# A change to a kernel

A Trainium2 kernel in raw Bass. Each change is traced through the code before it is run; then its result is given, and at the end why.

## The inputs

From the reference program:

~~~python
D_MODEL = 1024
BATCH = 1
SEQ = 256
DEPTH = 2
CHUNK = 64
N_A = DEPTH // 2
N_B = DEPTH - N_A
EPS = 1e-6
POOL_WINDOWS = (2, 4, 8, 16)
N_POOL = len(POOL_WINDOWS)
POOL_GD = D_MODEL // N_POOL
N_HEADS = 8
QK_NOPE = 128
QK_ROPE = 64
V_DIM = 128
Q_RANK = 384
KV_RANK = 256
ROPE_THETA = 10000.0
ATTN_SCALE = 1.0 / math.sqrt(QK_NOPE + QK_ROPE)
Q_BLOCK = 128
N_GROUPS = 4
EXPERTS_PER_GROUP = 8
N_EXPERTS = N_GROUPS * EXPERTS_PER_GROUP
TOP_K = 2
D_EXPERT = 512
ROW_BLOCK = 256
RMS_EPS = 1e-6
D_FF = 2816
DA_HEADS = 4
DA_HEAD_DIM = 64
DA_V_DIM = 2 * DA_HEAD_DIM
DA_WIDTH = DA_HEADS * DA_V_DIM
ML_HEADS = 4
ML_QK_DIM = 64
ML_V_DIM = 128
ML_WIDTH = ML_HEADS * ML_V_DIM
ML_CONV = 4
ML_QK_COLS = 2 * ML_HEADS * ML_QK_DIM
MIX_WIDTH = DA_WIDTH + ML_WIDTH
COLS = (DA_HEADS * 2 * DA_HEAD_DIM, DA_HEADS * 2 * DA_HEAD_DIM, DA_WIDTH,
        ML_QK_COLS, ML_WIDTH, ML_WIDTH, 2 * ML_HEADS)
SPLIT_IDX = tuple(int(s) for s in np.cumsum(COLS)[:-1])
def setup_inputs(seed=0):
    out = dict(first_inputs(seed))
    for name, value in second_inputs(seed + 1).items():
        if name != "x":
            out[name + "_2"] = value
    return out
def setup_inputs(seed=0):
    import zlib
    import numpy as np
    out = dict(_drawn_inputs(seed))
    spreads = {}
    factors = {'kv_norm': 5.195, 'q_norm': 8.0, 'router_group_b': 5.728, 'ml_conv_b_2': 7.256}
    for name, (base, spread) in spreads.items():
        noise = np.random.default_rng([zlib.crc32(name.encode()), seed]).standard_normal(out[name].shape)
        drawn = base * np.exp(spread * noise) if base else spread * noise
        out[name] = __import__('jax').numpy.asarray(drawn.astype(out[name].dtype))
    for name, factor in factors.items():
        out[name] = (out[name] * factor).astype(out[name].dtype)
    return out
~~~

## The kernel

This version passes the check below. Parts that the changes do not touch are left out, as marked.

~~~python
import math
from contextlib import ExitStack
import numpy as np
import concourse.bass as bass
from concourse import mybir
F32 = mybir.dt.float32
F32R = mybir.dt.float32r
U32 = mybir.dt.uint32
ALU = mybir.AluOpType
ACT = mybir.ActivationFunctionType
AX = mybir.AxisListType
EPS = 1e-6
# ... lines 13 to 53 left out
class Own:
    def __init__(self, sem):
        self.sem, self.n = sem, 0
    def up(self):
        self.n += 1
        return self.sem
# ... lines 60 to 111 left out
    return 0.8 - 0.6 * math.exp(-0.3 * l)
def end_unit(stage):
    return min([u for u in UNIT.values() if u > UNIT[stage]] + [UNITS])
def build(nc, W):
    with ExitStack() as ctx:
        top = [(nc.sbuf_base + 63) // 64 * 64]
        place = {}
        def sb(name, shape, dt=F32, at=None):
            size = int(np.prod(shape[1:])) * 4
            off = top[0] if at is None else at
            if at is None:
                place[name] = off
                top[0] = (off + size + 31) // 32 * 32
            return nc.alloc_sbuf_tensor_at(name, shape, dt, offset=off)
        def sem(name):
            return ctx.enter_context(nc.semaphore(name))
        RING = sb("RING", [128, HOME, SLOT])
        X = sb("X", [128, 2, 1024])
        XS = sb("XS", [128, 2, 1024])
        HT = sb("HT", [128, 8, 256])
        CS = sb("CS", [128, NCST])
        VE = sb("VE", [128, NVEC])
        RB = sb("RB", [128, 3, 1024])
        RR = sb("RR", [128, 72])
        JK = sb("JK", [128, 1024])
        SM = sb("SM", [128, 512])
        MH = sb("MH", [128, 16])
        WK = sb("WK", [128, 13440])
        IX = sb("IX", [128, 32], U32)
        FLAG = sb("FLAG", [128, 2], U32)
        SPLIT = sb("SPLIT", [128, HOME, 2, 2048], F32R, at=place["RING"])
        HTH = sb("HTH", [128, 2, 8, 128], F32R, at=place["HT"])
        HTL = sb("HTL", [128, 2, 8, 128], F32R, at=place["XS"])
        WR = sb("WR", [128, 13440], F32R, at=place["WK"])
        HFH = sb("HFH", [128, 22, 256], F32R, at=place["WK"])
        HFL = sb("HFL", [128, 22, 256], F32R, at=place["WK"] + 22 * 1024)
        GWH = sb("GWH", [128, 64], F32R)
        GWL = sb("GWL", [128, 64], F32R)
        PS = ctx.enter_context(nc.psum_tensor("PS", [128, 8, 512], F32))
        s_x_in = [sem("s_x_in0"), sem("s_x_in1")]
        s_ve, s_cs = sem("s_ve"), sem("s_cs")
        s_first, s_row, s_lam_in = sem("s_first"), [sem("s_row0"), sem("s_row1")], [sem("s_lam_in0"), sem("s_lam_in1")]
        s_slot = [sem(f"s_slot{i}") for i in range(NS)]
        s_out = sem("s_out")
        s_v, s_p = sem("s_v"), sem("s_p")
        s_sq, s_rs, s_xsa, s_xsd, s_x = (sem(n) for n in ("s_sq", "s_rs", "s_xsa", "s_xsd", "s_x"))
        s_mh = sem("s_mh")
        s_psq, s_prs, s_pt = sem("s_psq"), sem("s_prs"), sem("s_pt")
        s_tp, s_hth, s_htl = sem("s_tp"), sem("s_hth"), sem("s_htl")
        s_hi, s_lo, s_unit = sem("s_hi"), sem("s_lo"), sem("s_unit")
        s_pg, s_pht, s_po = sem("s_pg"), sem("s_pht"), sem("s_po")
        (s_hd, s_hc, s_lg, s_lt, s_lb, s_nm, s_sg, s_dd, s_ee, s_pick, s_cnt, s_most, s_S, s_G, s_flag) = (
            sem(n) for n in ("s_hd", "s_hc", "s_lg", "s_lt", "s_lb", "s_nm", "s_sg", "s_dd", "s_ee", "s_pick", "s_cnt",
                             "s_most", "s_S", "s_G", "s_flag"))
# ... lines 166 to 171 stand in the diff
            sem(n) for n in ("s_kh", "s_kl", "s_lsq", "s_lrs", "s_latv", "s_lata", "s_latp", "s_mo"))
        (s_tq, s_sw, s_qr, s_sc, s_pm, s_mx, s_ex, s_pw, s_pt3, s_ptc, s_pv, s_oh, s_ol) = (
            sem(n) for n in ("s_tq", "s_sw", "s_qr", "s_sc", "s_pm", "s_mx", "s_ex", "s_pw", "s_pt3", "s_ptc", "s_pv", "s_oh",
                             "s_ol"))
        s_ev, s_gs, s_hv, s_hfh, s_hfl, s_half = (sem(n) for n in ("s_ev", "s_gs", "s_hv", "s_hfh", "s_hfl", "s_half"))
        (s_r0, s_gr, s_vr, s_vt, s_gv, s_gx, s_gp, s_gwh, s_gwl, s_mq, s_mc, s_dv, s_mrc, s_mp1, s_mw, s_yd0, s_ysq, s_yrs, s_ydn,
         s_yt, s_qkc, s_mv1, s_cov, s_cos, s_mvc, s_so, s_unc, s_mdm, s_mmin, s_mxe, s_mqk, s_mem, s_mce,
         s_ms, s_ym, s_nsq, s_nrs, s_ymn) = (
            sem(n) for n in ("s_r0", "s_gr", "s_vr", "s_vt", "s_gv", "s_gx", "s_gp", "s_gwh", "s_gwl", "s_mq", "s_mc", "s_dv", "s_mrc", "s_mp1", "s_mw", "s_yd0",
                             "s_ysq", "s_yrs", "s_ydn", "s_yt", "s_qkc", "s_mv1", "s_cov", "s_cos", "s_mvc", "s_so", "s_unc",
                             "s_mdm", "s_mmin", "s_mxe", "s_mqk", "s_mem", "s_mce", "s_ms", "s_ym", "s_nsq", "s_nrs", "s_ymn"))
        slabs = slabs_of(W)
        RINGS = ring_of()
        def cs(name, p=128):
            o, w = CST[name]
            return CS[0:p, o:o + w]
        def ve(name):
            o, w = VEC[name]
            return VE[:, o:o + w]
        def row_of(name):
            o, w = ROWS[name]
            return W["rows"][0:1, o:o + w].to_broadcast([128, w])
        def slot_view(s):
            return RING[:, s, :] if s < HOME else WK[:, 13440 - SLOT:13440]
        def slab(name):
            return slot_view(RINGS[name][0])
        def landed(name):
            return s_slot[RINGS[name][0]], RINGS[name][1]
        def freed(name):
            if name == "pm":
                return s_pg, 8
            if name == "pool_w":
                return s_po, 8
            if name[0] == "gate":
                return s_gate, 32 * name[1] + name[2] + 1
            if name[0] == "up":
                return s_up, 32 * name[1] + name[2] + 1
            if name[0] == "down":
                return s_dn, 33 * name[1] + name[2] + name[3] + 1
            return s_unit, name[1] + 1
        def turn_base(stage):
            return {"moe0": 0, "mla": 4, "moe1": 8}[stage] if stage in ("moe0", "mla", "moe1") else 12 + 8 * SECOND.index(stage)
        mo = Area()
        w = [0]
        def al(n, of=None):
            w[0] += n
            assert w[0] <= 13440, w[0]
            return (WK if of is None else of)[:, w[0] - n:w[0]]
        mo.S = al(2048).rearrange("p (b n) -> p b n", b=2)
        mo.G = al(2048).rearrange("p (b n) -> p b n", b=2)
        mo.XE = al(2048).rearrange("p (k c n) -> p k c n", k=2, c=8)
        mo.GT = al(512).rearrange("p (k n) -> p k n", k=2)
        mo.HG = al(512).rearrange("p (k n) -> p k n", k=4)
        mo.HE = al(256).rearrange("p (k n) -> p k n", k=2)
        mo.Y = al(1024)
        mo.L = al(72).rearrange("p (b n) -> p b n", b=2)
        mo.G8, mo.M8, mo.V8, mo.E8 = (al(16).rearrange("p (b n) -> p b n", b=2) for _ in range(4))
        mo.T4 = al(64).rearrange("p (b g e) -> p b g e", b=2, g=4)
        mo.OH = al(8).rearrange("p (b n) -> p b n", b=2)
        mo.IG = al(2)
        mo.IE = al(4).rearrange("p (b n) -> p b n", b=2)
        mo.NM, mo.SG, mo.GP, mo.DD, mo.EE, mo.W1, mo.W2 = (al(2) for _ in range(7))
        mo.A1, mo.A2, mo.A, mo.GM, mo.PO = (al(64).rearrange("p (b n) -> p b n", b=2) for _ in range(5))
        assert w[0] <= 13440 - SLOT, w[0]
        mo.LT = SM[0:36, 256:512]
        mo.GO = SM[:, 128:192].rearrange("p (b n) -> p b n", b=2)
        mo.BUF = [WK[:, 6144 * k:6144 * k + 6144] for k in range(2)]
        mo.HFO = WK[:, 12288:12800].rearrange("p (f n) -> p f n", f=2)
        mo.GS = JK[:, 0:512].rearrange("p (f n) -> p f n", f=2)
# ... lines 241 to 309 left out
        def overflow_loads(sp, l):
            sp.wait_ge(s_cb, 32 * l + 32)
            sp.wait_ge(s_ya, 8 * l + 8)
# ... lines 313 to 355 left out
        def pool_program(po):
            own = Own(s_p)
            def inverse_rms(out, ss, n, after, times, done):
                q = times ** -2.0
                po.wait_ge(*after)
                po.tensor_scalar(out, ss, q / n, q * EPS, ALU.mult, ALU.add).then_inc(own.up(), 1)
                po.wait_ge(own.sem, own.n)
# ... lines 363 to 438 left out
        def pe_moe(pe, l):
# ... lines 440 to 457 left out
            pe.matmul(PS[:, 5, 32:64], cs("ones"), mo.A[:, 0, :], start=True, stop=False)
            pe.matmul(PS[:, 5, 32:64], cs("tri"), mo.A[:, 1, :], start=False, stop=True).then_inc(s_cnt, 1)
            pe.matmul(PS[:, 6, 0:32], cs("ones"), mo.A[:, 0, :], start=True, stop=False)
            pe.matmul(PS[:, 6, 0:32], cs("ones"), mo.A[:, 1, :], start=False, stop=True).then_inc(s_most, 1)
            def gather(g):
                pe.wait_ge(s_S, 4 * l + (2 if g == 0 else 4))
                for r in range(2):
                    if r == 0 and g:
                        pe.wait_ge(s_xe, 16 * l + 2 * g - 1)
                    if r == 1 and g:
                        pe.wait_ge(s_he, 32 * l + 4 * g - 1)
                    for c in range(4):
                        for b in range(2):
                            t = pe.matmul(PS[:, 2 + r, c * 128:c * 128 + 128],
                                          XS[:, b, (4 * r + c) * 128:(4 * r + c) * 128 + 128],
                                          mo.S[:, b, g * 128:g * 128 + 128], start=b == 0, stop=b == 1)
                    t.then_inc(s_ga, 1)
            def gate_rows(g):
                pe.wait_ge(s_xe, 16 * l + 2 * g + 2)
                pe.wait_ge(s_G, 4 * l + (2 if g == 0 else 4))
                pe.transpose(PS[:, 3, 0:128], mo.G[:, 0, g * 128:g * 128 + 128], ident)
                pe.transpose(PS[:, 3, 128:256], mo.G[:, 1, g * 128:g * 128 + 128], ident).then_inc(s_grt, 1)
            def gate_up(e):
                g, i = divmod(e, 4)
                pb = e % 2
                if e >= 2:
                    pe.wait_ge(s_hg, 32 * l + e - 1)
                for z, name in enumerate(("gate", "up")):
                    pe.wait_ge(*landed((name, l, e)))
                    v = slab((name, l, e)).rearrange("p (c n) -> p c n", c=8)
                    for c in range(8):
                        if z == 0 and i == 0 and c % 4 == 0:
                            pe.wait_ge(s_xe, 16 * l + 2 * g + c // 4 + 1)
                        for q in range(4):
                            t = pe.matmul(PS[32 * q:32 * q + 32, pb, z * 128:z * 128 + 128],
                                          mo.XE[:, g % 2, c, 32 * i:32 * i + 32], v[:, c, 128 * q:128 * q + 128],
                                          start=c == 0, stop=c == 7)
                    t.then_inc(s_up if z else s_gate, 1)
            def down(e):
                g, i = divmod(e, 4)
                pb = e % 2
                pe.wait_ge(s_hg, 32 * l + e + 1)
                if i == 0:
                    pe.wait_ge(s_gt, 8 * l + g + 1)
                if e % 4 == 3 and e < 31:
                    pe.wait_ge(s_xe, 16 * l + 2 * g + 4)
                    pe.wait_ge(s_gt, 8 * l + g + 2)
                if e:
                    pe.wait_ge(s_he, 32 * l + e)
                pe.transpose(PS[:, 3, 0:128], mo.HG[:, 2 + pb, :], ident).then_inc(s_ht, 1)
                pe.wait_ge(s_he, 32 * l + e + 1)
                if i == 0 and g:
                    pe.wait_ge(s_ya, 8 * l + g)
                    pe.wait_ge(s_yd, 8 * l + g)
                m = 4 if e < 31 else 2
# ... lines 513 to 523 stand in the diff
                    pe.wait_ge(s_flag, l + 1)
# ... lines 525 to 537 stand in the diff
                    if e % 4 == 0:
                        gather(e // 4)
                    gate_up(e)
                    if e % 4 == 0:
                        gate_rows(e // 4)
                if e:
                    down(e - 1)
                    if (e - 1) % 4 == 0 and e > 1:
                        combine((e - 1) // 4 - 1)
            combine(7)
# ... lines 548 to 553 stand in the diff
            return s_cx, 30 * l + (4 * g + 2 * b + h + 1 if g < 7 else 29 + b)
        def pe_overflow(pe, l):
            pe.wait_ge(s_gt, 8 * l + 8)
            pe.wait_ge(s_ya, 8 * l + 8)
            pe.wait_ge(s_x, 2 * (1 + 2 * l) + 2)
            for i in range(64):
                e, hf = divmod(i, 2)
                k = i % 2
                wg, wu, wd = (mo.BUF[k][:, 2048 * z:2048 * z + 2048] for z in range(3))
                pe.wait_ge(o_ld[l][k], 48 * (i // 2 + 1))
                views = [z.rearrange("p (c n) -> p c n", c=8) for z in (wg, wu)]
                dv = wd.rearrange("p (c n) -> p c n", c=2)
                for f in range(2):
                    if i:
                        pe.wait_ge(o_hf[l], 2 * i + f - 1)
                    for z in range(2):
                        for c in range(8):
                            t = pe.matmul(PS[:, f, z * 256:z * 256 + 256], views[z][:, c, f * 128:f * 128 + 128],
                                          HT[:, c, :], start=c == 0, stop=c == 7)
                    t.then_inc(o_up[l], 1)
                pe.wait_ge(o_hf[l], 2 * i + 2)
                if e and hf == 0:
                    pe.wait_ge(o_x[l], 2 * e)
                for f in range(2):
                    for b in range(2):
                        for h in range(2):
                            t = pe.matmul(PS[:, 4 + 2 * b + h, :], mo.HFO[:, f, b * 128:b * 128 + 128],
                                          dv[:, f, h * 512:h * 512 + 512], start=f == 0 and hf == 0,
                                          stop=f == 1 and hf == 1)
                t.then_inc(o_dn[l], 1)
            pe.wait_ge(o_silu[l], 128)
            pe.wait_ge(o_x[l], 64)
        def pe_mla(pe):
            n, ident = 2, CS[0:128, 0:128]
            for b in range(2):
                xs_done(pe, n)(b)
                for c in range(8):
                    t = pe.transpose(PS[:, c // 2, (c % 2) * 256 + b * 128:(c % 2) * 256 + b * 128 + 128], xs_chunk(b, c),
                                     ident)
                    if b and c % 2:
                        t.then_inc(s_tp, 1)
            hi, lo = unit_pair(0)
            pe.wait_ge(s_lo, 1)
            for b in range(2):
                for c in range(8):
                    if b == 0:
                        pe.wait_ge(s_kl, 4 * (c // 2) + c % 2 + 1)
                    t = three(pe, PS[:, 4, b * 256:b * 256 + 256],
                              (ml.HKH[:, c, b * 128:b * 128 + 128], ml.HKL[:, c, b * 128:b * 128 + 128]),
                              (hi[:, c, :], lo[:, c, :]), c == 0, c == 7)
            t.then_inc(s_unit, 1)
            hi, lo = unit_pair(1)
            pe.wait_ge(s_lo, 2)
            for c in range(8):
                t = three(pe, PS[:, 5, 0:256], (hi[:, c, :], lo[:, c, :]), (ml.HKH[:, c, :], ml.HKL[:, c, :]), c == 0, c == 7)
# ... lines 609 to 688 left out
            def scores(h):
# ... lines 690 to 694 left out
                elif h == 0:
# ... lines 696 to 773 left out
        def pe_rows(pe, stage, b):
            j, u0 = SECOND.index(stage), UNIT[stage]
            for i in range(4):
# ... lines 777 to 788 left out
                elif i % 2:
# ... lines 790 to 792 left out
        def pe_ffn(pe, stage, after):
# ... lines 794 to 803 left out
            for fp in range(2, 11):
                for z in range(2):
# ... lines 806 to 808 left out
                    for fq in range(2):
# ... lines 810 to 820 left out
                        elif z:
# ... lines 822 to 1051 left out
        def scalar_program(ac):
# ... lines 1053 to 1060 left out
            def hi(u):
                ac.wait_ge(*landed(("unit", u)))
                ac.activation(unit_part(u, 0), loaded(u), ACT.Copy).then_inc(s_hi, 1)
# ... lines 1064 to 1068 left out
            def norm(n, b):
# ... lines 1070 to 1072 left out
                ac.activation(XS[:, b, 0:512], X[:, b, 0:512], ACT.Copy, scale=SM[:, 2 + b:3 + b]).then_inc(s_xsa, 1)
            def halves(stage, b):
                base, gain = turn_base(stage) + 4 * b, ve(f"ng{stage[3]}{dict(ffn0=0, mix=2, ffn1=4)[stage[0:3] + stage[4:]]}")
                for c in range(8):
                    if c % 2 == 0:
                        ac.wait_ge(s_tp, base + c // 2 + 1)
                    ac.activation(HTH[:, b, c, :], PS[:, 4 + c // 2, (c % 2) * 128:(c % 2) * 128 + 128], ACT.Copy,
# ... lines 1080 to 1099 left out
                halves(stage, 1)
            def next_rows(stage):
                l, k = int(stage[3]), post_place(stage)[0]
                j = SECOND.index(stage)
                if stage == "ffn00":
                    ac.wait_ge(s_x, 2)
                else:
                    before = {"mix0": None, "ffn01": None, "ffn10": "ffn00", "mix1": "mix0", "ffn11": "ffn01"}[stage]
                    if before:
                        ac.wait_ge(s_pt, 2 * SECOND.index(before) + 2)
                    elif stage == "mix0":
                        ac.wait_ge(s_x, 10)
                    else:
                        ac.wait_ge(s_x, 2)
                ac.dma_start(RB[:, k, :], row_of(post_place(stage)[1])).then_inc(s_row[j % 2], 16)
                if stage[:3] == "mix":
                    if l:
                        ac.wait_ge(s_gv, 1)
                    else:
                        ac.wait_ge(s_lb, 2)
                    ac.dma_start(mx.LR, row_of(f"lam{l}")).then_inc(s_lam_in[l], 16)
            def moe(l):
                n = 1 + 2 * l
                base = turn_base(f"moe{l}")
                gain = ve(f"ffn{l}")
                for b in range(2):
                    norm(n, b)
                if l == 0:
                    ac.wait_ge(s_ve, 16)
                    ac.wait_ge(s_cs, 16)
                for j in (1, 3):
                    ac.wait_ge(s_tp, base + j + 1)
                    for c in (2 * j, 2 * j + 1):
                        ac.activation(HT[:, c, :], PS[:, j, (c % 2) * 256:(c % 2) * 256 + 256], ACT.Copy,
                                      scale=gain[:, c:c + 1]).then_inc(s_hc, 1)
                ac.wait_ge(s_nm, l + 1)
                for b in range(2):
                    ac.activation(SM[:, 16 + 4 * b:20 + 4 * b], mo.L[:, b, 0:4], ACT.Exp, bias=mo.NM[:, b:b + 1],
                                  accum_out=mo.SG[:, b:b + 1]).then_inc(s_sg, 1)
                ac.wait_ge(s_dd, l + 1)
                ac.activation(mo.EE, mo.DD, ACT.Exp).then_inc(s_ee, 1)
                ac.wait_ge(s_mh, 1)
                ac.activation(SM[0:1, 200 + l:201 + l], MH[0:1, 0:1], ACT.Silu)
                for e in range(33):
                    if e < 32:
                        g, pb = e // 4, e % 2
                        ac.wait_ge(s_up, 32 * l + e + 1)
                        if e >= 2:
                            ac.wait_ge(s_hg, 32 * l + e - 1)
                        ac.activation(mo.HG[:, pb, :], PS[:, pb, 0:128], ACT.Silu).then_inc(s_silu, 1)
                        if e % 4 == 0:
                            ac.wait_ge(s_grt, 8 * l + g + 1)
                            if g >= 2:
                                ac.wait_ge(s_cb, 32 * l + 4 * (g - 2) + 4)
# ... lines 1154 to 1165 stand in the diff
                    ac.wait_ge(s_cb, 32 * l + 32)
                    ac.wait_ge(s_x, 2 * n + 2)
                    for i in range(64):
                        for f in range(2):
                            ac.wait_ge(o_up[l], 2 * i + f + 1)
                            if i:
                                ac.wait_ge(o_hf[l], 2 * i + f - 1)
                            ac.activation(mo.GS[:, f, :], PS[:, f, 0:256], ACT.Silu).then_inc(o_silu[l], 1)
                    ac.wait_ge(o_dn[l], 64)
                    ac.wait_ge(o_x[l], 64)
            def mla():
                n, base = 2, turn_base("mla")
                for u in range(3):
                    hi(u)
                for b in range(2):
                    norm(n, b)
                for j in range(4):
                    ac.wait_ge(s_tp, base + j + 1)
                    chunk = [(c, PS[:, j, (c % 2) * 256:(c % 2) * 256 + 256]) for c in (2 * j, 2 * j + 1)]
                    for gain, dst in ((ve("kv_in"), ml.HKH), (ve("attn"), HTH)):
                        for c, o in chunk:
                            if dst is HTH:
                                ac.activation(HTH[:, :, c, :], pair(o), ACT.Copy, scale=gain[:, c:c + 1]).then_inc(s_kh, 1)
                            else:
                                ac.activation(dst[:, c, :], o, ACT.Copy, scale=gain[:, c:c + 1]).then_inc(s_kh, 1)
                hi(3)
                hi(4)
                ac.wait_ge(s_unit, 1)
                for b in range(2):
                    square(PS[:, 4, b * 256:b * 256 + 256], SM[:, 8 + b:9 + b], (s_lsq, b + 1))
                ac.wait_ge(s_unit, 2)
                ac.activation(ml.TQ[:, 0, :], PS[:, 5, 0:256], ACT.Copy).then_inc(s_lata, 1)
                hi(5)
                ac.wait_ge(s_latp, 2)
                for c in range(2):
                    ac.activation(ml.CKH[:, c, :], PS[:, 0, 256 * c:256 * c + 256], ACT.Copy,
                                  scale=ve("kv_norm")[:, c:c + 1]).then_inc(s_lata, 1)
                hi(6)
                ac.wait_ge(s_unit, 4)
                for b in range(2):
                    square(PS[:, 6 + b, 0:384], SM[:, 10 + b:11 + b], (s_lsq, b + 3))
                ac.wait_ge(s_latp, 6)
                for c in range(3):
                    ac.activation(ml.CQH[:, c, :], PS[:, 1 + c // 2, (c % 2) * 256:(c % 2) * 256 + 256], ACT.Copy,
                                  scale=ve("q_norm")[:, c:c + 1]).then_inc(s_lata, 1)
                hi(7)
                for b in range(2):
                    for hf in range(2):
                        i = 2 * b + hf
                        ac.wait_ge(*((s_latp, 7 + i) if i < 3 else (s_unit, 6)))
                        ac.activation(ml.V[:, b, hf * 512:hf * 512 + 512], PS[:, 4 + i, :], ACT.Copy).then_inc(s_lata, 1)
                def q_nope(q):
                    for z in range(2):
                        h = 4 * q + 2 * z
                        ac.wait_ge(*((s_unit, 7 + 2 * q) if z else (s_latp, 10 + 2 * q)))
                        ac.activation(ml.QN[:, h:h + 2, :], PS[:, 4 + z, :].rearrange("p (h n) -> p h n", h=2),
                                      ACT.Copy).then_inc(s_lata, 1)
                def q_rope(r):
# ... lines 1224 to 1227 left out
                    elif r == 0:
                        ac.wait_ge(s_latv, 3)
                    ac.activation(ml.TQ[:, k, :], PS[:, 6 + k, 0:256], ACT.Copy).then_inc(s_tq, 1)
# ... lines 1231 to 1237 left out
                def turn(h):
# ... lines 1239 to 1241 left out
                    ac.activation(ml.PT[:, h % 2, :], PS[:, 2, 0:384], ACT.Copy).then_inc(s_ptc, 1)
                def values(h):
                    ac.wait_ge(s_pv, h + 1)
                    ac.activation(HTH[:, :, h, :], pair(PS[:, 3, 0:256]), ACT.Copy).then_inc(s_oh, 1)
# ... lines 1246 to 1267 left out
            def ffn(stage):
# ... lines 1269 to 1277 left out
                for b in range(2):
                    ac.wait_ge(s_vt, 2 * i + b + 1)
                    ac.activation(HFH[:, 0:4, b * 128:b * 128 + 128], PS[:, 2 * b, :].rearrange("p (f n) -> p f n", f=4),
                                  ACT.Copy).then_inc(s_hfh, 1)
                def gated(f):
# ... lines 1283 to 1288 left out
                    ac.activation(HFH[:, f, :], ff.VV[:, f % 2, :], ACT.Copy).then_inc(s_hfh, 1)
# ... lines 1290 to 1300 left out
            def mix(stage):
                l, j = int(stage[3]), SECOND.index(stage)
                u0 = UNIT[stage]
                def head(i):
# ... lines 1305 to 1307 left out
                    ac.activation(mx.TQ[:, i % 2, :], PS[:, HEAD_BANK[i % 4], 0:256], ACT.Copy).then_inc(s_tq, 1)
                def column(h):
                    ac.wait_ge(*((s_unit, u0 + 5 + h // 2) if h % 2 else (s_mc, 2 * l + h // 2 + 1)))
                    ac.activation(mx.QK[:, h, 3:259], PS[:, HEAD_BANK[h], 0:256], ACT.Copy).then_inc(s_qkc, 1)
# ... lines 1312 to 1319 left out
                def probs(h):
# ... lines 1321 to 1323 left out
                    for i, (a, z) in enumerate(((0, 128), (128, 384))):
                        ac.activation(mx.P[:, h % 2, 1, a:z], mx.P[:, h % 2, 1, a:z], ACT.Copy,
                                      scale=s[:, 2 + i:3 + i]).then_inc(s_mp1, 1)
                def weights(h):
# ... lines 1328 to 1330 left out
                    ac.activation(mx.AT[:, h % 2, :], PS[:, 7, 0:384], ACT.Copy).then_inc(s_ptc, 1)
                def outs(h):
                    ac.wait_ge(s_pv, 8 + 4 * l + h + 1)
                    ac.activation(mx.YD[:, :, h * 128:h * 128 + 128], pair(PS[:, 4, 0:256]), ACT.Copy).then_inc(s_yd0, 1)
# ... lines 1335 to 1338 left out
                def turned(c, bank):
                    if c % 2 == 0:
                        ac.wait_ge(s_yt, 4 * l + {4: 1, 6: 2, 0: 3, 2: 4}[c])
                    ac.activation(HTH[:, :, c, :], pair(PS[:, bank, (c % 2) * 256:(c % 2) * 256 + 256]), ACT.Copy,
# ... lines 1343 to 1351 left out
                ac.activation(GWH[:, :], ve(f"gw{l}"), ACT.Copy).then_inc(s_gwh, 1)
                for b in range(2):
                    ac.wait_ge(*((s_unit, u0 + 2) if b else (s_r0, 2 * j + 1)))
                    ac.activation(mx.DV[:, b, :], PS[:, 2 * b, :], ACT.Copy).then_inc(s_dv, 1)
                    hi(u0 + 5 + 2 * b)
                    ac.wait_ge(*((s_unit, u0 + 4) if b else (s_r0, 2 * j + 2)))
                    ac.activation(mx.MV[:, b, :, 0:128], PS[:, 2 * b + 1, :].rearrange("p (h n) -> p h n", h=4),
                                  ACT.Copy).then_inc(s_mvc, 1)
# ... lines 1360 to 1444 left out
        def vector_program(dv):
            own = Own(s_v)
            def settle():
                dv.wait_ge(own.sem, own.n)
# ... lines 1449 to 1463 left out
            def post(stage, b):
# ... lines 1465 to 1471 left out
                dv.tensor_tensor(X[:, b, :], X[:, b, :], XS[:, b, :], ALU.add).then_inc(s_x, 1)
# ... lines 1473 to 1487 left out
            def pool():
# ... lines 1489 to 1494 left out
                for g in range(4):
# ... lines 1496 to 1499 left out
                    if g == 2:
# ... lines 1501 to 1504 left out
                        dv.tensor_tensor(X[:, 0, :], X[:, 0, :], RB[:, 0, :], ALU.add).then_inc(own.up(), 1)
                dv.wait_ge(s_xsa, 2)
                dv.tensor_tensor(X[:, 1, :], X[:, 1, :], RB[:, 0, :], ALU.add).then_inc(own.up(), 1)
                dv.wait_ge(s_po, 8)
                for b in range(2):
# ... lines 1510 to 1513 left out
                    dv.tensor_tensor(X[:, b, :], X[:, b, :], j, ALU.add).then_inc(s_x, 1)
            def route(l):
# ... lines 1516 to 1521 left out
                dv.tensor_tensor(mo.L, PS[:, 4, 0:72].rearrange("p (b n) -> p b n", b=2),
                                 RR[:, 36 * l:36 * l + 36].unsqueeze(1).to_broadcast([128, 2, 36]),
                                 ALU.add).then_inc(own.up(), 1)
# ... lines 1525 to 1543 left out
                for b in range(2):
                    dv.tensor_reduce(mo.E8[:, b, :], mo.T4[:, b, :, :].rearrange("p g e -> p e g"), AX.X,
                                     ALU.add).then_inc(own.up(), 1)
# ... lines 1547 to 1554 left out
                dv.scalar_tensor_tensor(mo.IE, mo.IG.unsqueeze(2).to_broadcast([128, 2, 2]), 8.0, mo.IE, ALU.mult,
                                        ALU.add).then_inc(own.up(), 1)
                dv.tensor_tensor(mo.DD, mo.V8[:, :, 1], mo.V8[:, :, 0], ALU.subtract).then_inc(s_dd, 1)
                dv.wait_ge(s_ee, l + 1)
                dv.tensor_scalar(mo.W1, mo.EE, 1.0, None, ALU.add).then_inc(own.up(), 1)
# ... lines 1560 to 1570 left out
                dv.tensor_tensor(mo.A, mo.A1, mo.A2, ALU.add).then_inc(s_pick, 1)
# ... lines 1572 to 1575 left out
                dv.tensor_tensor(mo.GM, mo.A1, mo.A2, ALU.add).then_inc(own.up(), 1)
                dv.tensor_scalar(mo.PO, mo.A, -BIG, BIG, ALU.mult, ALU.add).then_inc(own.up(), 1)
                settle()
                dv.wait_ge(s_cnt, l + 1)
                dv.tensor_tensor(mo.PO, mo.PO, PS[:, 5, 0:64].rearrange("p (b n) -> p b n", b=2),
                                 ALU.add).then_inc(own.up(), 1)
                settle()
                places(l, 0)
                dv.tensor_scalar(mo.GO, mo.PO, float(CAP), None, ALU.is_ge).then_inc(own.up(), 1)
                settle()
                dv.tensor_tensor(mo.GO, mo.GO, mo.GM, ALU.mult).then_inc(own.up(), 1)
                dv.wait_ge(s_most, l + 1)
                dv.tensor_reduce(SM[:, 192:193], PS[:, 6, 0:32], AX.X, ALU.max).then_inc(own.up(), 1)
                settle()
                dv.tensor_scalar(SM[:, 192:193], SM[:, 192:193], float(CAP), None, ALU.is_gt).then_inc(own.up(), 1)
                settle()
                dv.tensor_copy(FLAG[:, l:l + 1], SM[:, 192:193]).then_inc(s_flag, 1)
                places(l, 1)
                gates(l, 0)
            def places(l, phase):
                e0, n = ((0, 4), (4, 28))[phase]
                for b in range(2):
                    dv.tensor_tensor(mo.S[:, b, e0 * C:(e0 + n) * C].rearrange("p (e s) -> p e s", e=n),
                                     cs("iota")[:, 0:C].unsqueeze(1).to_broadcast([128, n, C]),
                                     mo.PO[:, b, e0:e0 + n].unsqueeze(2).to_broadcast([128, n, C]),
                                     ALU.is_equal).then_inc(s_S, 1)
            def gates(l, phase):
                e0, n = ((0, 4), (4, 28))[phase]
                dv.wait_ge(s_S, 4 * l + 2 * phase + 2)
                for b in range(2):
                    dv.tensor_tensor(mo.G[:, b, e0 * C:(e0 + n) * C].rearrange("p (e s) -> p e s", e=n),
                                     mo.S[:, b, e0 * C:(e0 + n) * C].rearrange("p (e s) -> p e s", e=n),
                                     mo.GM[:, b, e0:e0 + n].unsqueeze(2).to_broadcast([128, n, C]),
                                     ALU.mult).then_inc(s_G, 1)
            def moe(l):
                n, base = 1 + 2 * l, turn_base(f"moe{l}")
                gain = ve(f"ffn{l}")
                for b in range(2):
                    norm_tail(n, b)
                for j in (0, 2):
                    dv.wait_ge(s_tp, base + j + 1)
                    dv.tensor_tensor(HT[:, 2 * j:2 * j + 2, :], PS[:, j, :].rearrange("p (c n) -> p c n", c=2),
                                     gain[:, 2 * j:2 * j + 2].unsqueeze(2).to_broadcast([128, 2, 256]),
                                     ALU.mult).then_inc(s_hd, 1)
                route(l)
                def gathered(g):
                    for r in range(2):
                        dv.wait_ge(s_ga, 16 * l + 2 * g + r + 1)
                        if g >= 2:
                            dv.wait_ge(s_up, 32 * l + 4 * (g - 2) + 4)
                        dv.tensor_tensor(mo.XE[:, g % 2, 4 * r:4 * r + 4, :],
                                         PS[:, 2 + r, :].rearrange("p (c n) -> p c n", c=4),
                                         gain[:, 4 * r:4 * r + 4].unsqueeze(2).to_broadcast([128, 4, 128]),
                                         ALU.mult).then_inc(s_xe, 1)
                def add(g):
                    for b in range(2):
# ... lines 1632 to 1638 stand in the diff
                        if e % 4 == 0:
                            gathered(e // 4)
                        if e == 1:
                            gates(l, 1)
                        dv.wait_ge(s_silu, 32 * l + e + 1)
                        dv.tensor_tensor(mo.HG[:, 2 + pb, :], mo.HG[:, pb, :], PS[:, pb, 128:256],
                                         ALU.mult).then_inc(s_hg, 1)
                    if e:
                        d = e - 1
                        dv.wait_ge(s_ht, 32 * l + d + 1)
                        if d >= 2:
# ... lines 1650 to 1660 stand in the diff
                dv.wait_ge(s_flag, l + 1)
                over = dv.value_load(FLAG[0:1, l:l + 1], min_val=0, max_val=1)
                with dv.If(over > 0):
                    overflow(l)
            def overflow(l):
                dv.wait_ge(s_ya, 8 * l + 8)
                dv.wait_ge(s_x, 2 * (1 + 2 * l) + 2)
                for i in range(64):
                    e, hf = divmod(i, 2)
                    for f in range(2):
                        dv.wait_ge(o_silu[l], 2 * i + f + 1)
                        if i:
                            dv.wait_ge(o_dn[l], i)
                        dv.tensor_tensor(mo.HFO[:, f, :], mo.GS[:, f, :], PS[:, f, 256:512],
                                         ALU.mult).then_inc(o_hf[l], 1)
                    if hf:
                        for b in range(2):
                            x = X[:, b, :].rearrange("p (a n) -> p a n", a=2)
                            dv.wait_ge(o_dn[l], i + 1)
                            if e:
                                dv.wait_ge(o_x[l], 2 * e)
                            dv.scalar_tensor_tensor(x, PS[:, 4 + 2 * b:6 + 2 * b, :], mo.GO[:, b, e:e + 1], x, ALU.mult,
                                                    ALU.add).then_inc(o_x[l], 1)
                dv.wait_ge(o_x[l], 64)
            def mla():
                base, cos, sin = turn_base("mla"), cs("cos"), cs("sin")
                for u in range(3):
                    lo(u)
                for b in range(2):
                    norm_tail(2, b)
                for j in range(4):
                    for z, (gain, high, low) in enumerate(((ve("kv_in"), ml.HKH, ml.HKL), (ve("attn"), HTH, HTL))):
                        for c in (2 * j, 2 * j + 1):
                            dv.wait_ge(s_kh, 4 * j + 4)
                            if z:
                                dv.wait_ge(s_tp, base + 4)
                            src = PS[:, j, (c % 2) * 256:(c % 2) * 256 + 256]
                            if z:
                                dv.scalar_tensor_tensor(HTL[:, :, c, :], pair(src), gain[:, c:c + 1],
                                                        HTH[:, :, c, :].bitcast(F32), ALU.mult, ALU.subtract
                                                        ).then_inc(s_kl, 1)
                            else:
                                dv.scalar_tensor_tensor(low[:, c, :], src, gain[:, c:c + 1], high[:, c, :].bitcast(F32),
                                                        ALU.mult, ALU.subtract).then_inc(s_kl, 1)
                lo(3)
                lo(4)
                dv.wait_ge(s_lrs, 1)
                for b in range(2):
                    dv.tensor_scalar(ml.CKX[:, b, :], PS[:, 4, b * 256:b * 256 + 256], SM[:, 12 + b:13 + b], None,
                                     ALU.mult).then_inc(s_latv, 1)
                lo(5)
                dv.wait_ge(s_lata, 1)
                dv.tensor_tensor(ml.KR, ml.TQ[:, 0, :], cos, ALU.mult).then_inc(own.up(), 1)
                dv.wait_ge(s_latp, 1)
                dv.tensor_tensor(ml.R2, PS[:, 5, 256:512], sin, ALU.mult).then_inc(own.up(), 1)
                settle()
                dv.tensor_tensor(ml.KR, ml.KR, ml.R2, ALU.add).then_inc(s_latv, 1)
# ... lines 1718 to 1737 left out
                def rotate(r):
# ... lines 1739 to 1746 left out
                    dv.tensor_tensor(ml.QR[:, r, :], ml.QR[:, r, :], ml.R2, ALU.add).then_inc(s_qr, 1)
                def scores(h):
# ... lines 1749 to 1752 left out
                    dv.scalar_tensor_tensor(p, PS[:, h % 2, 0:384], ATT, cs("mask"), ALU.mult, ALU.add).then_inc(s_pm, 1)
# ... lines 1754 to 1786 left out
                for b in range(2):
                    x = X[:, b, :].rearrange("p (a n) -> p a n", a=2)
                    dv.wait_ge(*((s_unit, 14) if b else (s_mo, 1)))
                    dv.tensor_tensor(x, x, PS[:, 4 + 2 * b:6 + 2 * b, :], ALU.add).then_inc(s_x, 1)
# ... lines 1791 to 1830 left out
            def mix(stage):
# ... lines 1832 to 1837 left out
                def rotate(q):
# ... lines 1839 to 1845 left out
                    dv.tensor_tensor(dst, dst, mx.R2, ALU.add).then_inc(s_qr, 1)
                def scores(h):
                    for d in range(2):
# ... lines 1849 to 1852 left out
                        dv.scalar_tensor_tensor(p, PS[:, 5 + d, 0:384], 0.125, cs("mask"), ALU.mult,
                                                ALU.add).then_inc(s_pm, 1)
# ... lines 1855 to 1869 left out
                def conv(h):
# ... lines 1871 to 1873 left out
                    dv.tensor_scalar(co, mx.QK[:, h, 0:256], cw[:, h:h + 1], cb[:, h:h + 1], ALU.mult,
                                     ALU.add).then_inc(s_cov, 1)
                    for j in range(1, 4):
                        dv.wait_ge(s_cov, at + j)
                        dv.scalar_tensor_tensor(co, mx.QK[:, h, j:j + 256], cw[:, 4 * j + h:4 * j + h + 1], co, ALU.mult,
                                                ALU.add).then_inc(s_cov, 1)
# ... lines 1880 to 1885 left out
                def decays(h):
# ... lines 1887 to 1890 left out
                    dv.tensor_scalar(e[:, 0:256], PS[:, 0, 0:256], mx.UT[:, 0, h:h + 1], 0.0, ALU.add,
                                     ALU.min).then_inc(s_mmin, 1)
                    dv.tensor_scalar(e[:, 256:384], PS[:, 0, 256:384], mx.UT[:, 1, h:h + 1], 0.0, ALU.add,
# ... lines 1894 to 1927 left out
                dv.tensor_reduce(mx.LT[:, 0:2], lv[:, :, 0, :], AX.X, ALU.add).then_inc(s_gv, 1)
# ... lines 1929 to 1932 left out
                dv.tensor_scalar(mx.GI[r4, :], PS[0:4, 4, 0:256], gb[r4, 0:1], None, ALU.add).then_inc(s_gv, 1)
                dv.tensor_scalar(mx.GF[r4, :], PS[0:4, 4, 256:512], gb[r4, 1:2], None, ALU.add).then_inc(s_gv, 1)
# ... lines 1935 to 1942 left out
                dv.tensor_tensor_scan(mx.FC[r4, :], mx.GF[r4, :], mx.GF[r4, :], 0.0, ALU.add,
                                      ALU.bypass).then_inc(own.up(), 1)
                dv.tensor_scalar(mx.LT[:, 4:5], mx.LT[:, 4:5], lam_init(l), None, ALU.add).then_inc(own.up(), 1)
# ... lines 1946 to 1951 left out
                dv.tensor_tensor(mx.NEM[r4, :], mx.FC[r4, :], mx.MM[r4, :], ALU.add).then_inc(s_gv, 1)
# ... lines 1953 to 2161 left out
~~~

## The check

Each version is built for the chip and then run in the instruction-level simulator with its race detector on. The run must end, and the outputs must be finite and agree with the reference within bounds. A version can fail by a data race, a semaphore race, a deadlock, NaN or inf, wrong values, a read of memory that it has not written, or a refusal by the build. The simulator fills memory that was never written with NaN and refuses most reads of bytes that still belong to an earlier tile.

## Change 1, to the kernel above

~~~diff
--- before.py
+++ after.py
@@ -166,6 +166,7 @@
         (s_ga, s_xe, s_gate, s_up, s_silu, s_hg, s_grt, s_gt, s_ht, s_he, s_dn, s_ya, s_yd, s_cb, s_cx) = (
             sem(n) for n in ("s_ga", "s_xe", "s_gate", "s_up", "s_silu", "s_hg", "s_grt", "s_gt", "s_ht", "s_he", "s_dn",
                              "s_ya", "s_yd", "s_cb", "s_cx"))
+        s_yqa, s_yqd = sem("s_yqa"), sem("s_yqd")
         o_ld = [[sem(f"o_ld{l}{k}") for k in range(2)] for l in range(2)]
         o_up, o_silu, o_hf, o_dn, o_x = ([sem(f"{n}{l}") for l in range(2)] for n in ("o_up", "o_silu", "o_hf", "o_dn", "o_x"))
         (s_kh, s_kl, s_lsq, s_lrs, s_latv, s_lata, s_latp, s_mo) = (
@@ -513,11 +514,19 @@
                 for z in range(4 // m):
                     pe.wait_ge(*landed(("down", l, e, z)))
                     v = slab(("down", l, e, z))[:, 0:1024 * m].rearrange("p (c n) -> p c n", c=m)
-                    for h in range(2):
+                    if e < 30:
+                        for h in range(2):
+                            for c in range(m):
+                                f = m * z + c
+                                t = pe.matmul(PS[32 * i:32 * i + 32, 4 + h, :], mo.HE[:, pb, 32 * f:32 * f + 32],
+                                              v[:, c, 512 * h:512 * h + 512], start=f == 0, stop=f == 3)
+                    else:
                         for c in range(m):
                             f = m * z + c
-                            t = pe.matmul(PS[32 * i:32 * i + 32, 4 + h, :], mo.HE[:, pb, 32 * f:32 * f + 32],
-                                          v[:, c, 512 * h:512 * h + 512], start=f == 0, stop=f == 3)
+                            for q in range(4):
+                                t = pe.matmul(PS[32 * q:32 * q + 32, 0 if pb else 2, 0:256],
+                                              mo.HE[:, pb, 32 * f:32 * f + 32], v[:, c, 256 * q:256 * q + 256],
+                                              start=f == 0, stop=f == 3)
                     t.then_inc(s_dn, 1)
             def combine(g):
                 if g == 0:
@@ -525,13 +534,16 @@
                 pe.wait_ge(s_ya, 8 * l + g + 1)
                 pe.wait_ge(s_yd, 8 * l + g + 1)
                 pe.wait_ge(s_gt, 8 * l + g + 1)
+                if g == 7:
+                    pe.wait_ge(s_yqa, 4 * l + 4)
+                    pe.wait_ge(s_yqd, 4 * l + 4)
                 for b in range(2):
                     for h in range(2):
-                        if b:
+                        if b and g < 7:
                             pe.wait_ge(*added(l, g, 0, h))
-                        elif g:
+                        elif b == 0 and g:
                             pe.wait_ge(*added(l, g - 1, 1, h))
-                        pe.matmul(PS[:, 6 + h, :], mo.GT[:, g % 2, b * 128:b * 128 + 128],
+                        pe.matmul(PS[:, sum_bank(g, b) + h, :], mo.GT[:, g % 2, b * 128:b * 128 + 128],
                                   mo.Y[:, h * 512:h * 512 + 512], start=True, stop=True).then_inc(s_cb, 1)
             for e in range(33):
                 if e < 32:
@@ -548,6 +560,8 @@
             over = pe.value_load(FLAG[0:1, l:l + 1], min_val=0, max_val=1)
             with pe.If(over > 0):
                 pe_overflow(pe, l)
+        def sum_bank(g, b):
+            return 0 if g == 7 and b else 6
         def added(l, g, b, h):
             if g == 7 and h == 1:
                 return s_x, 2 * (1 + 2 * l) + b + 1
@@ -1154,12 +1168,22 @@
                             ac.activation(mo.GT[:, g % 2, :], PS[:, 3, 0:256], ACT.Copy).then_inc(s_gt, 1)
                         if e == 8 and l == 1:
                             next_rows("ffn00")
-                    if e and (e - 1) % 4 == 3:
+                    if e and e < 32 and (e - 1) % 4 == 3:
                         g = (e - 1) // 4
-                        ac.wait_ge(s_dn, 33 * l + e + (1 if e == 32 else 0))
+                        ac.wait_ge(s_dn, 33 * l + e)
                         if g:
                             ac.wait_ge(s_cb, 32 * l + 4 * g)
                         ac.activation(mo.Y[:, 0:512], PS[:, 4, :], ACT.Copy).then_inc(s_ya, 1)
+                    if e == 30:
+                        ac.wait_ge(s_dn, 33 * l + 30)
+                        ac.wait_ge(s_cb, 32 * l + 28)
+                        ac.activation(mo.Y[0:64, 0:512], PS[0:64, 4, :], ACT.Copy).then_inc(s_ya, 1)
+                    if e > 30:
+                        ac.wait_ge(s_dn, 33 * l + (31 if e == 31 else 33))
+                        for q in (0, 1):
+                            ac.activation(mo.Y[32 * e - 928:32 * e - 896, 256 * q:256 * q + 256],
+                                          PS[32 * q:32 * q + 32, 2 if e == 31 else 0, 0:256],
+                                          ACT.Copy).then_inc(s_yqa, 1)
                 ac.wait_ge(s_flag, l + 1)
                 over = ac.value_load(FLAG[0:1, l:l + 1], min_val=0, max_val=1)
                 with ac.If(over > 0):
@@ -1632,7 +1656,7 @@
                         for h in range(2):
                             x = X[:, b, h * 512:h * 512 + 512]
                             dv.wait_ge(s_cb, 32 * l + 4 * g + 2 * b + h + 1)
-                            dv.tensor_tensor(x, x, PS[:, 6 + h, :], ALU.add).then_inc(added(l, g, b, h)[0], 1)
+                            dv.tensor_tensor(x, x, PS[:, sum_bank(g, b) + h, :], ALU.add).then_inc(added(l, g, b, h)[0], 1)
                 for e in range(33):
                     if e < 32:
                         pb = e % 2
@@ -1650,11 +1674,21 @@
                             dv.wait_ge(s_dn, 33 * l + d - 1)
                         dv.tensor_copy(mo.HE[:, d % 2, :], PS[:, 3, 0:128]).then_inc(s_he, 1)
                         g = d // 4
-                        if d % 4 == 3:
-                            dv.wait_ge(s_dn, 33 * l + d + (2 if d == 31 else 1))
+                        if d % 4 == 3 and g < 7:
+                            dv.wait_ge(s_dn, 33 * l + d + 1)
                             if g:
                                 dv.wait_ge(s_cb, 32 * l + 4 * g)
                             dv.tensor_copy(mo.Y[:, 512:1024], PS[:, 5, :]).then_inc(s_yd, 1)
+                        if d == 29:
+                            dv.wait_ge(s_dn, 33 * l + 30)
+                            dv.wait_ge(s_cb, 32 * l + 28)
+                            dv.tensor_copy(mo.Y[0:64, 512:1024], PS[0:64, 5, :]).then_inc(s_yd, 1)
+                        if d == 31:
+                            for k in range(2):
+                                dv.wait_ge(s_dn, 33 * l + (33 if k else 31))
+                                for q in (2, 3):
+                                    dv.tensor_copy(mo.Y[64 + 32 * k:96 + 32 * k, 256 * q:256 * q + 256],
+                                                   PS[32 * q:32 * q + 32, 0 if k else 2, 0:256]).then_inc(s_yqd, 1)
                         if d % 4 == 0 and e > 1:
                             add(g - 1)
                 add(7)
~~~

### Trace

1. Hunks in order.
 - Hunk 1: two new semaphores, `s_yqa` and `s_yqd`.
 - Hunk 2: `down(e)` for e = 30, 31 writes four 256-column quarters to PSUM bank 2 (e=30) or bank 0 (e=31), one quarter per 32-partition quadrant.
 - Hunk 3: `combine(7)` waits for both new semaphores; its b=1 sums go to banks 0 and 1, without the `added` wait.
 - Hunk 4: `sum_bank`.
 - Hunk 5: ScalarE evacuates `mo.Y` rows 0:64 at e=30, then quarters q = 0, 1 at e = 31, 32.
 - Hunk 6: the `add` source bank.
 - Hunk 7: VectorE copies rows 0:64 at d=29, and quarters q = 2, 3 at d=31.

2. Does the count of `s_dn` still hold? For e<31, `m = 4` gives one increment, so `down(e)` ends at 33l+e+1. For e=31, `m = 2` gives two, 32 and 33. ScalarE waits for 30 (after expert 29), 31 (expert 30) and 33 (expert 31). VectorE waits for 30, 31 and 33. All match. `freed` for "down" uses the same counts.

3. Is the quarter matmul the same product? `mo.HE[:, pb, 32f:32f+32]` is K=128, M=32. The output `PS[32q:32q+32, ..., 0:256]` uses `v[:, c, 256q:256q+256]`. Over f = 0..3 each quadrant gets start at f=0 and stop at f=3. The four groups interleave in one bank, but the Trainium skill's PSUM page makes the `first_mm` clear cover the bank only in the quadrants written, and calls groups in different quadrants independent. For e=31, z=0 covers f = 0, 1 and z=1 covers f = 2, 3, so sums continue across the two slabs. `gate_up` has the same form. Correct.

4. Does each quarter land in its right rows? ScalarE at e=31: `32*e-928` = 64, rows 64:96, from bank 2, columns 0:256 and 256:512. At e=32 rows 96:128 come from bank 0. VectorE k=0 gives 64:96 from bank 2, k=1 gives 96:128 from bank 0, columns 512:768 and 768:1024. Expert 30 is i=2 and expert 31 is i=3, so these rows match. With rows 0:64 from banks 4 and 5, every byte of `mo.Y` is rewritten. Starts are multiples of 32 with 32 partitions, fp32 from PSUM to SBUF, engines that may read PSUM. The dim-0 rule is kept; input and output start quadrants differ, which costs a hold on VectorE only.

5. Is bank 2 free for `down(30)`? Its last writer is `gather(7)` r=0; the reader is `gathered(7)`, and `gate_up(28)` waited for `s_xe` 16l+14+2 = 16l+16 by c=4. Closed.
 Is bank 0 free for `down(31)`? It held `gate_up(30)`. ScalarE reads half via `s_silu`, then VectorE multiplies and increments `s_hg` to 31; `down(31)` waits for `s_hg` 32. Closed.

6. Are banks 0 and 1 free for `combine(7)` b=1? Bank 0 is read by the quarter copies: ScalarE makes 2+2 = 4 increments a layer, VectorE 4, and the waits are 4l+4 on each. For l=1 that is 8. Bank 1 held `gate_up(31)`, read before `s_hg` 32. Banks 6 and 7 for b=0: `added(l, 6, 1, h)` gives `s_cx` 30l+27 and 30l+28. Closed.

7. Can `mo.Y` be overwritten while `combine(6)` reads it? Both engines wait for `s_cb` 32l+28 at e=30 / d=29, before any write of group 7. `combine(6)` ends at exactly 28. Later quarter writes follow in the same queue. `combine(7)` waits `s_ya` 8l+8: e = 4, 8, ..., 28 gives 7, e=30 the eighth. `s_yd`: d = 3..27 gives 7, d=29 the eighth. Closed.

8. Deadlock? At e=30 PE issues `gate_up(30)` (`s_hg` 29), then `down(29)`. ScalarE issues silu 30 before its wait for `s_dn` 30. VectorE issues HG(30), HE(29), then waits for `s_dn` 30, which needs only `s_he` 30. `combine(6)` at PE's e=29 needs `s_cx` from `add(5)` and from `add(6)`, the latter in VectorE's e=29. So 28 arrives.
 At e=31: silu 31 precedes the wait for `s_dn` 31; HE(30) is issued by VectorE at e=31 with no new wait. At e=32: VectorE copies HE(31) and then waits for 33; PE's `down(31)` needs only that copy. `combine(7)` follows. No cycle.

9. Does dropping the `added(7,0,h)` wait break anything? `add(7)` reads banks 6, 7 for b=0 and 0, 1 for b=1, each after its own `s_cb` count 29..32. The read-after-write of `X` on VectorE: add(7,1,h) waits for `s_cb`, which PE raised after waiting for `s_cx` 30l+28, the completion of add(6,1,1). `s_cx` remains one engine's counter, 30 a layer. Closed.

10. What writes banks 0 and 1 next? For l=0, `pe_mla` transposes batch 0 into banks `c // 2` = 0..3, while VectorE may still owe add(7,1,h). Does `xs_done(pe, 2)(0)` cover it? Its body is left out. It is called once ahead of all eight chunks, so it should cover the whole of `XS[:, 0, :]`. ScalarE's printed line writes only columns 0:512 under `s_xsa`, and `s_xsd` names the other half, which `norm_tail(2, 0)` would write. In VectorE's program that follows `add(7)`, and the Trainium skill describes that queue as strict FIFO with the next op starting only when the pipe is empty. The earlier PSUM reads are then finished. The old code leaned on the same order at l=1, where the later stage's transposes fill banks 4..7 (`halves` reads `4 + c // 2`) and old b=1 sums sat in 6 and 7. The unseen body is the residual risk.
 In overflow, `pe_overflow` waits for `s_x` 2(1+2l)+2, after the last add, before writing banks 0 and 1. Closed.

11. Bank collision? ScalarE reads quadrants 0, 1 of bank 2 while VectorE may read quadrants 2, 3; bank 0 likewise. The Trainium skill's PSUM page measured different quadrants of one bank as clean. PE writes bank 0 in `down(31)` while bank 2 is read: different banks. `combine(7)` writes bank 0 after all eight copies. Closed.

12. `sum_bank` is a sibling of `added` inside `build`, resolved when called. Two further semaphores: the printed names, slots included, total under the 256 on the core, of which some are reserved. No SBUF growth.

13. Weighing: no certain fault was found. The riskiest access is the b=1 sum in banks 0 and 1. Entry is closed by `pe.wait_ge(s_yqa, 4 * l + 4)`, its `s_yqd` twin and `s_hg` 32; exit is closed by `add(7)` preceding `norm_tail` in VectorE's queue. The forecast is a pass, with a small chance of a data race at the `mla` transposes or at the shared-bank reads.

Verdict before the run: it passes the check (chance of passing: 84 in 100).

### Result

The version passed the check.

## Why change 1 passed

A near version failed with a data race:

~~~text
PsumBankConflict: PSUM bank conflict (core 0): PE WRITE(PS) and the earlier Activation READ(PS) both use PSUM bank 2, partitions 0-31, and nothing orders them: the earlier instruction is Activation instruction #65 and engine PE is only synchronized with Activation instructions through #64.
Prior Instruction I-24696 : ACT Activation wait:S[s_dn]>=31 out=[dt.float32@WK_60_set+867584:[[13440, 32], [1, 256]]] in=[dt.float32@PS_set+1024:[[4096, 32], [1, 256]], 0, 1, 0] func=ActivationFunctionType.Copy  update:S[s_yqa]++1
[cut]
~~~

From that version to this one:

~~~diff
--- before.py
+++ after.py
@@ -525,5 +525,5 @@
                             f = m * z + c
                             for q in range(4):
-                                t = pe.matmul(PS[32 * q:32 * q + 32, 2, 256 * pb:256 * pb + 256],
+                                t = pe.matmul(PS[32 * q:32 * q + 32, 0 if pb else 2, 0:256],
                                               mo.HE[:, pb, 32 * f:32 * f + 32], v[:, c, 256 * q:256 * q + 256],
                                               start=f == 0, stop=f == 3)
@@ -1183,5 +1183,5 @@
                         for q in (0, 1):
                             ac.activation(mo.Y[32 * e - 928:32 * e - 896, 256 * q:256 * q + 256],
-                                          PS[32 * q:32 * q + 32, 2, 256 * (e - 31):256 * (e - 30)],
+                                          PS[32 * q:32 * q + 32, 2 if e == 31 else 0, 0:256],
                                           ACT.Copy).then_inc(s_yqa, 1)
                 ac.wait_ge(s_flag, l + 1)
@@ -1689,5 +1689,5 @@
                                 for q in (2, 3):
                                     dv.tensor_copy(mo.Y[64 + 32 * k:96 + 32 * k, 256 * q:256 * q + 256],
-                                                   PS[32 * q:32 * q + 32, 2, 256 * k:256 * k + 256]).then_inc(s_yqd, 1)
+                                                   PS[32 * q:32 * q + 32, 0 if k else 2, 0:256]).then_inc(s_yqd, 1)
                         if d % 4 == 0 and e > 1:
                             add(g - 1)
~~~

The easiest place to break is PE's `down(31)`. It can issue while ScalarE still reads expert 30's quarters.

PE waits there for `s_hg` 32l+32 and `s_he` 32l+31 and 32l+32. None of these covers ScalarE's `s_yqa` copies, and `combine(7)` waits for `s_yqa` only later.

In the near version both experts wrote bank 2, with columns chosen by `256 * pb`. The message names the pair: a PE write, and an Activation read that waited on `s_dn`>=31, writes the Y rows from partition 64, reads bank 2 and increments `s_yqa`. The printed `pe.matmul` is the likely writer. Disjoint columns do not help. The deciding rule, from the message and the Trainium skill's PSUM page, is that engines conflict per bank and 32-partition quadrant.

The line that keeps it right is `0 if pb else 2`, matched in both readers. Bank 0's previous user is `gate_up(30)`. ScalarE's silu read and VectorE's product of that bank precede `s_hg` 32l+31, and `down(31)` waits for 32l+32.

The near version's VectorE copies of expert 30 lacked an order against `down(31)` too. No message named them (not run).

The trace in hindsight. The forecast was right. Step 5 (bank 0 free through `s_hg`) and step 11 ("different banks") decided it.

Two statements are false. Step 4 says that differing input and output start quadrants cost a hold on VectorE. The Vector page's model compares each start quadrant with that of the last read or write in the same memory, so that difference alone holds nothing; correctness is not touched. Step 10 says "the next op starting only when the pipe is empty". The Vector page adds that a next op that is not held starts earlier, and that the drain is no visibility fence. So that clause does not show the add(7) reads finished; PE's wait for `s_xsd`, which the later `norm_tail(2, 0)` in the same VectorE queue raises, does.

Step 10 also rested on the left-out bodies of `xs_done` and `norm_tail`, and step 12 on the unprinted `NS`. The pass settles that the build accepts the semaphore count and the simulator the `mla` transposes; it does not settle the chip. The counts in steps 2, 4, 6, 7 and 9 recompute correctly.

To carry over. When successive matmul outputs are repacked into column halves of one PSUM bank, check that the second write waits for the other engines' reads of the first in each quadrant. If it does not, and nothing else orders the two (such as readers that wait until both writes are done), add that wait or give it a bank whose earlier readers are already covered by its waits.
